# A change to a kernel

A Trainium2 kernel in raw Bass. Each change is traced through the code before it is run; then its result is given, and at the end why.

## The inputs

From the reference program:

~~~python
D_MODEL = 1024
BATCH = 1
SEQ = 256
DEPTH = 2
GRID_W = 64
CTX_LEN = 256
HEAD_DIM = 64
MLA_HEADS = D_MODEL // (2 * HEAD_DIM)
MLA_Q_RANK = 3 * D_MODEL // 8
MLA_KV_RANK = D_MODEL // 4
MLA_NOPE = HEAD_DIM
MLA_ROPE = HEAD_DIM // 2
MLA_QK = MLA_NOPE + MLA_ROPE
MLA_V = HEAD_DIM
NA_HEADS = D_MODEL // (2 * HEAD_DIM)
NA_WIN_ROWS = 8
NA_WIN_COLS = 16
D_IN = MLA_Q_RANK + MLA_KV_RANK + MLA_ROPE + 3 * NA_HEADS * HEAD_DIM
ROPE_THETA = 10000.0
Q_BLOCK = 128
CONV_WIDTH = 31
PEER_HEADS = 8
PEER_N_KEYS = 128
PEER_N_EXPERTS = PEER_N_KEYS * PEER_N_KEYS
PEER_TOPK = 16
PEER_KEY_DIM = 256
PEER_TOKEN_BLOCK = 128
EPS = 1e-6
CHUNK = 64
RMS_EPS = 1e-6
D_FF = 2816
DA_HEADS = 4
DA_HEAD_DIM = 64
DA_V_DIM = 2 * DA_HEAD_DIM
DA_WIDTH = DA_HEADS * DA_V_DIM
ML_HEADS = 4
ML_QK_DIM = 64
ML_V_DIM = 128
ML_WIDTH = ML_HEADS * ML_V_DIM
ML_CONV = 4
ML_QK_COLS = 2 * ML_HEADS * ML_QK_DIM
MIX_WIDTH = DA_WIDTH + ML_WIDTH
SPLIT_IDX = tuple(int(s) for s in np.cumsum(COLS)[:-1])
def setup_inputs(seed=0):
    out = dict(first_inputs(seed))
    for name, value in second_inputs(seed + 1).items():
        if name != "x":
            out[name + "_2"] = value
    return out
def setup_inputs(seed=0):
    import zlib
    import numpy as np
    out = dict(_drawn_inputs(seed))
    spreads = {}
    factors = {'g_norm1': 2.741,
     'mla_g_qa': 8.0,
     'mla_g_kva': 4.627,
     'mla_g_q': 8.0,
     'mla_g_k': 8.0,
     'na_g_q': 8.0,
     'na_g_k': 8.0,
     'na_rpb': 6.724,
     'conv_b_pw1': 18.234,
     'conv_b_ln': 8.297,
     'ml_conv_b_2': 7.95,
     'g_norm2': 3.027,
     'conv_b_dw': 8.0,
     'conv_g_ln': 2.979,
     'conv_b_pw2': 3.104}
    for name, (base, spread) in spreads.items():
        noise = np.random.default_rng([zlib.crc32(name.encode()), seed]).standard_normal(out[name].shape)
        drawn = base * np.exp(spread * noise) if base else spread * noise
        out[name] = jnp.asarray(drawn.astype(out[name].dtype))
    for name, factor in factors.items():
        out[name] = (out[name] * factor).astype(out[name].dtype)
    return out
~~~

## The kernel

This version passes the check below. Parts that the changes do not touch are left out, as marked.

~~~python
import itertools
import math
from collections import namedtuple
from contextlib import ExitStack
import numpy as np
import concourse.bass as bass
from concourse import mybir
F32 = mybir.dt.float32
F32R = mybir.dt.float32r
U32 = mybir.dt.uint32
ALU = mybir.AluOpType
ACT = mybir.ActivationFunctionType
# ... lines 13 to 16 left out
T = 256
TB = T // P
S2 = 2 * T
GRID_W = 64
H = 8
NOPE, ROPE = 64, 32
QK = NOPE + ROPE
# ... lines 24 to 45 left out
ROW_RING, MOD_ROWS = 7, 80
# ... lines 47 to 95 left out
    at, out = 0, {}
# ... lines 97 to 106 left out
def constants():
    at, out = 0, {}
    for name, n in [("ident", P), ("ones", P), ("zeros", P), ("pair", P), ("iota", P), ("rot_da", P),
                    ("rot_mla", ROPE), ("sel", ML_H * P), ("eps", 1), ("eps4", 1), ("fold", 2), ("token", WAVE),
# ... lines 111 to 122 left out
class Plan:
# ... lines 124 to 132 left out
    def rotate(pos, uses, period, times, among):
# ... lines 134 to 136 left out
        out = [Use(u, uses[u] + units[:k].count(u) + 1, per[u]) for k, u in enumerate(units)]
# ... lines 138 to 152 left out
    def products(self, period, times=1, tiles=None):
# ... lines 154 to 156 left out
        for k, u in enumerate(uses):
# ... lines 158 to 164 left out
        for b in range(BANKS):
            own = [k for k, o in enumerate(out) if o.bank == b and not o.on_tile]
# ... lines 167 to 170 left out
    def product(self, tile=None):
        return self.products(1, 1, [tile])[0]
NHEADNORM = 5
def block_of(l, wave):
    return [b for b, c in enumerate(QUERY_COLS[l]) if c.start <= WAVE * wave < c.stop][0]
def gather_order():
    order = {"pe": {}, "act": {}, "dve": {}}
    def put(what, *which, **beats):
        for engine, beat in beats.items():
# ... lines 180 to 201 left out
    for b, base in enumerate(CONV_BEATS):
# ... lines 203 to 207 left out
        for i, c in enumerate(PW1_ORDER):
            put("pw1", b, c, pe=glu + GLU_STEP * i, act=glu + GLU_STEP * i + 2, dve=glu + GLU_STEP * i + 3)
        first_tap = glu + GLU_STEP * PW1_ORDER.index(TAPPED[0]) + 3
        for n, c in enumerate(TAPPED):
# ... lines 212 to 216 left out
        for n, group in enumerate(DIRECT):
            first = glu + GLU_STEP * max(PW1_ORDER.index(c) for c in group) + 3 + n * DIRECT_BEATS
            for i, part in enumerate(range(0, TAPS, DIRECT_PART)):
# ... lines 220 to 255 left out
S0 num3 S1 sub2 S2 T0 S3 sub3 T1 O0 S4 T2 out4 S5 T3 O1 out5 S6 T4 out6 S7 T5 O2 sub0 out7 T6 T7 O3
# ... lines 257 to 284 left out
def make_plan():
# ... lines 286 to 289 left out
    def ada_products(part, tiles, banks, turn_bank):
        before, plan.bank_set = plan.bank_set, banks
        rows = plan.products(len(tiles) // 4, 1, tiles[3::4])
# ... lines 293 to 327 left out
    a["rope_q"] = [plan.product() for _ in range(4)]
    hn(4)
    a["rope_k"] = [plan.product() for _ in range(4)]
# ... lines 331 to 381 left out
    def ffn(f):
# ... lines 383 to 386 left out
        a["gu"] = plan.products(2, 11)
# ... lines 388 to 407 left out
def bass_two_blocks(nc, stream, mod_rows_in, c_rows, x_cols, ctx_cols, cols_in, const_in, tab_attn, tab_mix, rpb_windows, keys_in, kept_in, gain_rows,
                    experts, out):
    plan, PL = make_plan()
    exp_scale_m = QK ** -0.5
    exp_scale_n = NOPE ** -0.5
    with ExitStack() as ctx:
        def sb(name, shape, dt=F32):
            return ctx.enter_context(nc.sbuf_tensor(name, shape, dt))
        def sem(name):
            return ctx.enter_context(nc.semaphore(name))
# ... lines 418 to 457 left out
            for name, n in sizes:
                got[name] = arena[:, at:at + n]
                at += n
            assert at <= T * NKEY, at
            return got
        A = carve([("a2", KC * S2), ("ctx", KC * T), ("cq", 3 * T), ("ckv", 2 * S2), ("kr", S2),
                   ("qn", 4 * T), ("kn", 4 * S2), ("vn", 4 * S2), ("qm", H * T), ("km", H * S2), ("vm", 4 * S2),
                   ("tab", 2 * T + TB * T), ("nb", TB * H * T), ("oT", KC * T), ("pt", 2 * 4 * T), ("spare", D)])
        mod_flat = mod_rows[:, :, :].rearrange("p q n -> p (q n)")
        a2 = A["a2"].rearrange("p (c t) -> p c t", c=KC)
        ctx_t = A["ctx"].rearrange("p (c t) -> p c t", c=KC)
        cq = A["cq"].rearrange("p (c t) -> p c t", c=3)
        ckv = A["ckv"].rearrange("p (c t) -> p c t", c=2)
        kr = A["kr"]
        qn = A["qn"].rearrange("p (c t) -> p c t", c=4)
        kn = A["kn"].rearrange("p (c t) -> p c t", c=4)
        vn = A["vn"].rearrange("p (b n) -> p b n", b=4)
        qm = A["qm"].rearrange("p (h t) -> p h t", h=H)
        km = A["km"].rearrange("p (h t) -> p h t", h=H)
        vm = A["vm"].rearrange("p (b n) -> p b n", b=4)
        cos_m, sin_m = A["tab"][:, 0:T], A["tab"][:, T:2 * T]
        na_mask = A["tab"][:, 2 * T:].rearrange("p (b k) -> p b k", b=TB)
        nb = A["nb"].rearrange("p (b r h k) -> p b r h k", b=TB, r=T // GRID_W, h=H)
        oT = A["oT"].rearrange("p (c t) -> p c t", c=KC)
        hn_buf = [sq[:, :], sq[:, :], sq[:, :], A["a2"][:, 0:KC * T], sq[:, :]]
# ... lines 483 to 488 stand in the diff
        R = carve([("keys", 2 * H * NKEY), ("hb", 2 * D), ("q", 2 * H * T), ("s", 2 * 2 * NKEY), ("s2", 2 * NKEY),
                   ("tv", 2 * TOPK), ("ti", 2 * TOPK), ("tf", 2 * TOPK), ("cand", 2 * TOPK * TOPK),
                   ("bv", TOPK), ("bp", TOPK), ("ab", 4 * TOPK), ("res", 2 * TOPK), ("inv", 1),
                   ("idx", PICKS), ("gate", PICKS), ("raw", PICKS), ("act", PICKS),
                   ("diag", DIAGS * WAVE), ("y", HALF), ("uv", ARENA_PAIRS * 2 * D),
                   ("pad", KC * (T + TAPS - 1)), ("acc", KC * P), ("sqr", KC * WIDEST), ("sg", 2 * WIDEST),
                   ("tmp", 2 * P), ("taps", TAP_DIAGS * P)])
        sub_keys = R["keys"].rearrange("p (m n) -> p m n", m=2 * H)
        h_rows = R["hb"].rearrange("p (b n) -> p b n", b=2)
        pq = R["q"].rearrange("p (m t) -> p m t", m=2 * H)
        score = R["s"].rearrange("p (r e k) -> p r e k", r=2, e=2)
        score2 = R["s2"].rearrange("p (e k) -> p e k", e=2)
        top_v = R["tv"].rearrange("p (e k) -> p e k", e=2)
        top_i = R["ti"].bitcast(U32).rearrange("p (e k) -> p e k", e=2)
        top_f = R["tf"].rearrange("p (e k) -> p e k", e=2)
        cand, cand2, best, best_p = R["cand"][:, 0:TOPK * TOPK], R["cand"][:, TOPK * TOPK:], R["bv"], R["bp"].bitcast(U32)
        ab_u = R["ab"][:, 0:2 * TOPK].bitcast(U32).rearrange("p (e k) -> p e k", e=2)
        ab_f = R["ab"][:, 2 * TOPK:4 * TOPK].rearrange("p (e k) -> p e k", e=2)
        eq = R["cand"].rearrange("p (e k a) -> p e k a", e=2, k=TOPK)
        pick = R["res"].rearrange("p (e k) -> p e k", e=2)
        expert = R["idx"].bitcast(U32)
        gate, act_raw, act_out = R["gate"], R["raw"], R["act"]
        diag = R["diag"].rearrange("p (r n) -> p r n", r=DIAGS)
        y_wave = R["y"]
        folded = R["y"][:, 0:2 * P].rearrange("p (e c t) -> p e c t", e=2, c=4)
# ... lines 514 to 535 left out
        pw_tmp = R["tmp"].rearrange("p (b t) -> p b t", b=2)
# ... lines 537 to 562 left out
        heads = [(P, A["qn"], NOPE, "na_g_q"), (P, A["kn"], NOPE, "na_g_k"), (QK, A["qm"][0:QK, :], QK, "g_q"),
                 (QK, A["km"][0:QK, 0:4 * S2], QK, "g_k"), (QK, A["km"][0:QK, 4 * S2:8 * S2], QK, "g_k")]
        halves = lambda a: [a[:, 0:D], a[:, D:2 * D]]
        c_row = mod_flat[:, 0:D]
        row_ring = halves(A["oT"]) + halves(A["pt"]) + [A["spare"], mod_flat[:, D:2 * D], A["ctx"][:, D:2 * D]]
# ... lines 568 to 576 left out
        A_BASE = {key: KC * place for place, key in enumerate(BLOCKS)}
# ... lines 578 to 592 left out
        consts_loaded = sem("consts_loaded")
        cols_first = sem("cols_first")
        cond_zero = sem("cond_zero")
        bias_loaded = sem("bias_loaded")
        table_loaded = sem("table_loaded")
        dve_order = sem("dve_order")
        cond_ready = sem("cond_ready")
        mod_turned = sem("mod_turned")
        c_row_loaded = sem("c_row_loaded")
        c_row_ready = sem("c_row_ready")
        row_landed = [sem(f"row_landed{r}") for r in range(ROW_RING)]
        row_dot = sem("row_dot")
        held_loaded = sem("held_loaded")
        kept_loaded = [sem(f"kept_loaded{i}") for i in range(KEPT + 2)]
        squares_ready = sem("squares_ready")
        scaled_ready = sem("scaled_ready")
        normed_ready = sem("normed_ready")
        a_ready = sem("a_ready")
        chunk_added = sem("chunk_added")
        chunk_squared = sem("chunk_squared")
        late_added = sem("late_added")
        root_log = sem("root_log")
        latent_sq = sem("latent_sq")
        latent_normed = sem("latent_normed")
        vn_ready = sem("vn_ready")
# ... lines 618 to 624 stand in the diff
        probs_ready = sem("probs_ready")
        logits_ready = sem("logits_ready")
        gate_exp = sem("gate_exp")
        keys_loaded = sem("keys_loaded")
        rows_ready = sem("rows_ready")
        expert_ready = sem("expert_ready")
        pair_landed = [sem(f"pair_landed{r}") for r in range(PAIR_RING)]
        dot_done = sem("dot_done")
        gelu_done = sem("gelu_done")
        diag_ready = sem("diag_ready")
        v_used = sem("v_used")
        y_copied = sem("y_copied")
        gate_set = sem("gate_set")
        block_squared = sem("block_squared")
        act_ready = sem("act_ready")
        gate_summed = sem("gate_summed")
        up_summed = sem("up_summed")
        w_ready = sem("w_ready")
        sig_ready = sem("sig_ready")
        glu_tanh = sem("glu_tanh")
        half_bias_ready = sem("half_bias_ready")
        biases_ready = sem("biases_ready")
        conv_ready = sem("conv_ready")
        tap_diag = sem("tap_diag")
        tap_used = sem("tap_used")
# ... lines 650 to 685 left out
        def wait_product(eng, pr, i=0, back=0):
            sems = tile_done if pr.on_tile else bank_ready
            eng.wait_ge(sems[pr.unit], pr.ready_per * i + (pr.ready - back * pr.ready_per))
        def wait_taken(eng, pr, i=0):
# ... lines 690 to 706 left out
        FEEDS = {k: 8 * (j + 1) for j, k in enumerate(NORM_KEYS)}
# ... lines 708 to 731 left out
        def _(sp):
# ... lines 733 to 738 left out
            def run_loads(loads):
                k = 0
                while k < len(loads):
                    if isinstance(loads[k][0], list):
                        uses, times, first = loads[k]
                        with sp.Fori(0, times) as i:
                            for q, u in enumerate(uses):
# ... lines 746 to 774 left out
            for at, step in plan.marks + [(n_tiles, None)]:
# ... lines 776 to 782 left out
                elif step == "out":
                    wait_product(sp, PL["attn"]["vm"][3])
                    sp.wait_ge(row_dot, MOD_ROWS)
# ... lines 786 to 796 left out
                sp.wait_ge(rows_added, TB * (len(BLOCKS) - 1) + b + 1)
                sp.dma_start(out[:, b, :], h_tok[:, b, :]).then_inc(stored, 16)
            sp.wait_ge(stored, 16 * TB)
        @block.gpsimd
        def _(pool):
            def weight_rows(first, end):
                for k in range(first, end):
                    if k == 6:
                        pool.wait_ge(scaled_ready, FEEDS["ctx"])
                    if k >= ROW_RING:
                        pool.wait_ge(row_dot, k - ROW_RING + 1)
                    pool.dma_start(row_ring[k % ROW_RING], mod_rows_in[k]).then_inc(row_landed[k % ROW_RING], 16)
            def attn():
                pool.wait_ge(mod_turned, 4)
                pool.dma_start(c_row, c_rows).then_inc(c_row_loaded, 16)
                weight_rows(0, SPREAD_AT)
                wait_taken(pool, PL["attn"]["kr"])
                pool.tensor_copy(km[NOPE:QK, :, :], kr[NOPE:QK, :].unsqueeze(1).to_broadcast([ROPE, H, S2])) \
                    .then_inc(kr_spread, 1)
                pool.wait_ge(bias_loaded, 16 * T // GRID_W)
                pool.wait_ge(table_loaded, 16)
                pool.wait_ge(kr_spread, 1)
                for b in range(TB):
                    weight_rows(SPREAD_AT if b == 0 else BIAS_AT[b - 1], BIAS_AT[b])
                    if b:
                        pool.wait_ge(nb_ready, b)
# ... lines 823 to 828 stand in the diff
                        pool.wait_ge(expert_ready, k // TOPK + 1)
                    if k >= PAIR_RING:
                        pool.wait_ge(v_used, k - PAIR_RING + 1)
                    if k == ARENA_PAIRS:
                        wait_product(pool, PL["gather", 0]["late", KC - 1])
                    at = k % PICKS
                    pool.indirect_dma_start(
                        out=pair_of(k), out_offset=None, in_=experts[k // PICKS],
                        in_offset=bass.IndirectOffsetOnAxis(ap=expert[:, at:at + 1], axis=0)) \
                        .then_inc(pair_landed[k % PAIR_RING], 16)
            for name, k in phases:
                if name == "attn":
                    attn()
                elif name == "gather":
                    gather()
        @block.scalar
        def _(act):
            act.dma_start(h_res[:, :, :], x_cols).then_inc(x_loaded, 16)
            act.dma_start(con[:, :], const_in).then_inc(consts_loaded, 16)
            act.dma_start(ctx_t, ctx_cols).then_inc(ctx_loaded, 16)
            act.dma_start(cols[:, COLS_FIRST:NCOL], cols_in[:, COLS_FIRST:NCOL]).then_inc(consts_loaded, 16)
            def load_tables():
                n_rows = T // GRID_W
                act.dma_start(A["tab"], tab_attn).then_inc(table_loaded, 16)
                for r in range(n_rows):
                    half = slice(GRID_W * (r % 2), GRID_W * (r % 2 + 1))
# ... lines 855 to 863 left out
            def ada(part):
# ... lines 865 to 872 left out
                square_input(A["ctx"], "ctx")
# ... lines 874 to 877 left out
            def square_input(src, key):
                act.activation(sq[:, :], src, ACT.Square).then_inc(squares_ready, 1)
# ... lines 880 to 977 left out
            def copy_product(pr, dst, src, i=0):
                wait_product(act, pr, i)
                taken(act.activation(dst, src, ACT.Copy), pr)
            def attn():
                pl = PL["attn"]
                shift("lat", lambda c: a2[:, c, 0:T], lambda c: mod[:, 0, c, 0:1])
                shift("ctx", lambda c: a2[:, c, T:S2], lambda c: mod[:, 0, c, 1:2])
# ... lines 985 to 992 left out
                copy_product(pl["kr"], kr[NOPE:QK, :], bank(pl["kr"])[NOPE:QK, :])
                wait_taken(act, pl["kr"])
                act.activation(sq[:, 0:3 * T], A["cq"], ACT.Square).then_inc(latent_sq, 1)
                act.activation(sq[:, 3 * T:3 * T + 2 * S2], A["ckv"], ACT.Square).then_inc(latent_sq, 1)
# ... lines 997 to 1000 left out
                def head_square(j):
                    rows, src = heads[j][0:2]
                    if j in (1, 2, 4):
                        act.wait_ge(head_normed, (0, 1, 2, 0, 3)[j])
                    act.activation(hn_buf[j][0:rows, 0:src.shape[-1]], src, ACT.Square).then_inc(head_sq, 1)
                def head_root(j):
                    rows, src, width = heads[j][0:3]
                    for c, pr in enumerate(pl["hn"][j]):
# ... lines 1009 to 1019 left out
                for j in range(4):
                    pr = pl["qup"][j]
                    copy_product(pr, qm[0:QK, 2 * j:2 * j + 2, :],
                                 bank(pr)[0:QK, :].rearrange("p (h t) -> p h t", h=2))
                wait_taken(act, pl["qup"][3])
                head_square(2)
                for h in range(H):
                    copy_product(pl["kup"][h], km[0:NOPE, h, :], bank(pl["kup"][h])[0:NOPE, :])
# ... lines 1028 to 1056 left out
            def gather():
# ... lines 1058 to 1079 left out
                def rows(v):
                    if v >= 2:
                        act.wait_ge(dot_done, WAVE_PICKS * (v - 1))
                    for half, pr in enumerate(pl["rows", v]):
# ... lines 1084 to 1375 left out
        def _(pe):
# ... lines 1377 to 1406 left out
            def sum_squares(pr, src, n, key=None, rows=P, ones=None):
                claim(pr)
                for k in range(n):
                    ins = pe.matmul(bank(pr)[0:rows, 0:src(k).shape[-1]], ones if ones is not None else const("ones"),
                                    src(k), start=(k == 0), stop=(k == n - 1))
# ... lines 1412 to 1423 left out
            def ada_block(part, q, i=0):
# ... lines 1425 to 1427 left out
                for m, t in enumerate(tiles[4 * q:4 * q + 4]):
# ... lines 1429 to 1457 left out
            def turn(pr, pieces):
                claim(pr)
                for dst, src, rows in pieces:
                    ins = pe.transpose(dst, src, const("ident", slice(0, rows), 0, rows))
                finish(ins, pr)
            def attn():
                pl = PL["attn"]
                def head_sums(j):
                    rows, src, width = heads[j][0:3]
                    pe.wait_ge(head_sq, j + 1)
                    for c, pr in enumerate(pl["hn"][j]):
                        ones = const("ones", slice(0, rows), 0, rows) if width == QK else const("pair")
# ... lines 1470 to 1473 left out
                for m, t in enumerate(pl["t_cq"]):
# ... lines 1475 to 1479 left out
                for m, t in enumerate(pl["t_ckv"]):
# ... lines 1481 to 1485 left out
                linear(t, bank(pr)[NOPE:QK, :], both, b=ROPE).then_inc(tile_done[t.unit], 1)
                for m, t in enumerate(pl["t_qn"]):
# ... lines 1488 to 1492 left out
                sum_squares(pl["sum_ckv"], lambda k: sq[:, 3 * T + k * S2:3 * T + (k + 1) * S2], 2)
                for m, t in enumerate(pl["t_kn"]):
# ... lines 1495 to 1498 left out
                for m, t in enumerate(pl["t_vn"]):
# ... lines 1500 to 1512 left out
                for j in range(4):
                    pr = pl["qup"][j]
                    claim(pr)
                    for e in range(2):
                        h = 2 * j + e
                        for k, t in enumerate(pl["t_qup"]):
                            ins = pe.matmul(bank(pr)[0:QK, T * e:T * (e + 1)],
                                            weights[:, t.unit, QK * h:QK * (h + 1)], cq[:, k, :],
# ... lines 1521 to 1527 left out
                for h in range(H):
                    pr = pl["kup"][h]
                    claim(pr)
                    for k, t in enumerate(pl["t_kvup"]):
                        ins = pe.matmul(bank(pr)[0:NOPE, :], kept[t.at][:, P * h:P * h + NOPE], ckv[:, k, :],
                                        start=(k == 0), stop=(k == 1))
                    finish(ins, pr)
                head_sums(2)
                for b in range(4):
                    pr = pl["vm"][b]
                    claim(pr)
                    for k, t in enumerate(pl["t_kvup"]):
                        ins = pe.matmul(bank(pr), ckv[:, k, P * b:P * (b + 1)],
                                        kept[t.at].rearrange("p (h n) -> p h n", h=H)[:, :, NOPE:P],
                                        start=(k == 0), stop=(k == 1))
                    finish(ins, pr)
                def rope(products, src):
                    for c, pr in enumerate(products):
                        claim(pr)
                        finish(pe.matmul(bank(pr)[NOPE:QK, :], const("rot_mla", slice(NOPE, QK)), src(c),
                                         start=True, stop=True), pr)
                pe.wait_ge(vn_ready, 4)
                head_sums(3)
                pe.wait_ge(head_normed, 3)
                rope(pl["rope_q"], lambda c: qm[NOPE:QK, 2 * c:2 * c + 2, :])
                head_sums(4)
                pe.wait_ge(head_normed, 4)
                rope(pl["rope_k"][0:2], lambda c: km[NOPE:QK, 2 * c:2 * c + 2, 0:T])
                pe.wait_ge(head_normed, 5)
                rope(pl["rope_k"][2:4], lambda c: km[NOPE:QK, 2 * c + 4:2 * c + 6, 0:T])
                for what, i in pl["order"]:
                    pr = pl[what, i]
# ... lines 1560 to 1566 stand in the diff
                        else:
                            rows = slice(64 * (h % 2), 64 * (h % 2) + 64)
                            q, k = qn[rows, (h - H) // 2, P * qb:P * (qb + 1)], kn[rows, (h - H) // 2, :]
                        finish(pe.matmul(bank(pr), q, k, start=True, stop=True), pr)
                    elif what == "T":
                        pe.wait_ge(probs_ready, i + 1)
                        turn(pr, [(bank(pr)[:, P * k:P * (k + 1)], probs[:, i % AHEAD, P * k:P * (k + 1)], P)
                                  for k in range(4)])
                    else:
                        wait_taken(pe, pl["T", 4 * i + 3])
                        claim(pr)
                        v, hh = (vm, 2 * i) if 2 * i < H else (vn, 2 * i - H)
                        for k in range(4):
                            for e in range(2):
                                ins = pe.matmul(bank(pr)[64 * e:64 * (e + 1), 0:T],
                                                v[:, k, 64 * (hh + e):64 * (hh + e + 1)],
                                                p_turn[(2 * i + e) % 4][:, k, :], start=(k == 0), stop=(k == 3),
                                                skip_group_check=True)
                        finish(ins, pr)
                wait_taken(pe, pl["O", H - 1])
                for m, pr in enumerate(pl["out"]):
                    claim(pr)
                    finish(out_columns(m, bank(pr)[:, 0:P], block_cols[0]), pr)
                    if m:
                        sum_chunk(PL["gather", 0]["norm"], "first", m - 1)
                sum_chunk(PL["gather", 0]["norm"], "first", KC - 1)
            def turn_rows(s, products, chunks):
                for pr in products:
                    claim(pr)
                if s:
                    for _ in range(SEAM_PRODUCTS):
                        pe.matmul(bank(products[3]), const("ident"), con[:, 0:HALF], start=True, stop=True)
                for b in range(TB):
# ... lines 1600 to 1602 left out
                    for j, pr in enumerate(products):
                        for i, c in enumerate(chunks(j)):
# ... lines 1605 to 1628 left out
            def y_rows_of(tb, half, o, b, start):
                at = slice(P * tb, P * (tb + 1))
                cut = slice(HALF * half, HALF * (half + 1))
                for n, (v, w) in enumerate(((v_hi, w_hi), (v_lo, w_hi), (v_hi, w_lo))):
# ... lines 1633 to 1642 left out
            def last_matrices(pl, i, outs, counts, gated_before):
                for n, o in enumerate(outs):
# ... lines 1645 to 1650 left out
                for n, o in enumerate(outs):
                    for half in range(2):
                        y_rows_of(1, half, o, n, False).then_inc(part_used, 1)
            def gather():
# ... lines 1655 to 1689 left out
                def rows(v):
# ... lines 1691 to 1693 left out
                    for half, pr in enumerate(pl["rows", v]):
# ... lines 1695 to 1725 left out
                def pw1(b, c):
# ... lines 1727 to 1729 left out
                    for e, t in enumerate(pl["t", "pw1", b, c]):
# ... lines 1731 to 1814 left out
            def mix(l):
# ... lines 1816 to 1843 left out
                def rope(c):
                    pr = pl["rope", c]
                    wait_taken(pe, pl["z", 2 * c])
                    wait_taken(pe, pl["z", 2 * c + 1])
                    claim(pr)
                    finish(pe.matmul(bank(pr), const("rot_da"), z[:, 2 * c:2 * c + 2, :], start=True, stop=True), pr)
# ... lines 1850 to 1854 left out
                def values_of(what, y0):
                    def part(m):
                        o = MIX_SPLIT.index((what, m))
                        for j in range(2):
# ... lines 1859 to 1861 left out
                            for b in range(TB):
                                at = slice(P * b, P * (b + 1))
                                for n, (a, w) in enumerate(((a_hi, w_hi), (a_lo, w_hi), (a_hi, w_lo))):
# ... lines 1865 to 1895 left out
                def scores(i):
# ... lines 1897 to 1899 left out
                    for c, pr in enumerate((pl["S", i], pl["S_second", i])):
# ... lines 1901 to 1937 left out
                steps = {"gate": gate, "z": project, "rope": rope, "u": gate_turn, "vl": values_of("vl", 2),
# ... lines 1939 to 1946 left out
        def _(dve):
            order = {"n": 0, "i": None, "per": 0}
            def link(ins):
                ins.then_inc(dve_order, 1)
                order["n"] += 1
                n = order["n"]
                dve.wait_ge(dve_order, n if order["i"] is None else order["i"] * order["per"] + n)
# ... lines 1954 to 1961 left out
            def gains(part):
                l = ADA_PARTS[part][0]
                for k, m, e, g in ([(0, 8, 0, "g_norm1"), (1, 8, 1, "g_norm1")], [(2, 32, 0, "g_norm2")],
                                   [(3, 8, 0, "g_norm1")], [(4, 32, 0, "g_norm2")])[part]:
                    ins = dve.scalar_tensor_tensor(out=gain[:, k, :], in0=mod[:, l, m:m + 8, e], scalar=1.0,
                                                   in1=col(g, 8 * l, 8), op0=ALU.add, op1=ALU.mult)
                link(ins)
            def ada(part):
# ... lines 1970 to 1973 left out
                bias = col("b_ada", 48 * l + first, n).unsqueeze(2).to_broadcast([P, n, 2])
                ins = dve.tensor_tensor(mod[:, l, first:first + n],
                                        bank(pr)[:, 0:2 * n].rearrange("p (m e) -> p m e", e=2), bias, ALU.add)
# ... lines 1977 to 1979 left out
            def row_dots(first, end):
                if first == 0:
                    dve.wait_ge(c_row_ready, 1)
                for k in range(first, end):
# ... lines 1984 to 1986 left out
                    dve.scalar_tensor_tensor(out=tile, in0=tile, scalar=1.0, in1=c_row, op0=ALU.mult, op1=ALU.mult,
                                             accum_out=mod[:, l, m, 0:1]).then_inc(row_dot, 1)
            def add_bias(l, first, n):
                link(dve.tensor_tensor(mod[:, l, first:first + n, 0], mod[:, l, first:first + n, 0],
                                       col("b_ada", 48 * l + first, n), ALU.add))
            def ada_rows(part):
                l, first, end = ADA_PARTS[part]
                first, n = 4 * first, 4 * (end - first)
                dve.wait_ge(row_dot, sum(ROW_TILES[0:part]))
# ... lines 1996 to 2051 left out
            def post_rows(s):
# ... lines 2053 to 2057 left out
                for b in range(TB):
                    dve.wait_ge(row_sq, TB * (2 * s + 1) + b + 1)
                    link(dve.tensor_tensor(gained[:, b, :], y_tok(b), gains_post[:, s, :], ALU.mult))
                    dve.wait_ge(rows_rooted, TB * (2 * s + 1) + b + 1)
                    dve.scalar_tensor_tensor(out=h_tok[:, b, :], in0=gained[:, b, :], scalar=row_root[:, 3, b:b + 1],
                                             in1=h_tok[:, b, :], op0=ALU.mult, op1=ALU.add).then_inc(rows_added, 1)
            def apply_norm(key, pr, src, g, dst, signal):
                r = inverse(key, pr)
                for c in range(KC):
                    dve.scalar_tensor_tensor(out=dst(c), in0=src(c), scalar=g(c), in1=r, op0=ALU.mult,
                                             op1=ALU.mult).then_inc(signal, 1)
            def attn():
                pl = PL["attn"]
                apply_norm("lat", pl["norm"][0], lambda c: h_res[:, c, :], lambda c: gain[:, 0, c:c + 1],
                           lambda c: a2[:, c, 0:T], scaled_ready)
                apply_norm("ctx", pl["norm"][1], lambda c: ctx_t[:, c, :], lambda c: gain[:, 1, c:c + 1],
                           lambda c: a2[:, c, T:S2], scaled_ready)
                row_dots(0, 24)
                for pr, r, src, n, g in ((pl["sum_cq"], rstd[:, 0, :], cq, 3, "g_qa"),
                                         (pl["sum_ckv"], kv_rstd, ckv, 2, "g_kva")):
                    wait_taken(dve, pr)
                    for c in range(n):
                        ins = dve.scalar_tensor_tensor(out=src[:, c, :], in0=src[:, c, :], scalar=col(g, c), in1=r,
                                                       op0=ALU.mult, op1=ALU.mult)
                    ins.then_inc(latent_normed, 1)
                rows_of = lambda n: slice(0, n)
                q_gain = small[:, 224:226]
                dve.tensor_scalar(q_gain[:, 0:1], col("na_g_q"), exp_scale_n, None, ALU.mult)
                link(dve.tensor_scalar(q_gain[:, 1:2], col("g_q"), exp_scale_m, None, ALU.mult))
                def head_apply(j):
                    rows, src, width, g = heads[j]
                    gain_col = q_gain[rows_of(rows), j // 2:j // 2 + 1] if j in (0, 2) else col(g, rows=rows_of(rows))
                    for pr_c, pr in enumerate(pl["hn"][j]):
                        part = slice(512 * pr_c, 512 * (pr_c + 1))
                        r = hn_buf[j][0:rows, part]
                        wait_taken(dve, pr)
                        ins = dve.scalar_tensor_tensor(out=src[:, part], in0=src[:, part],
                                                       scalar=gain_col, in1=r, op0=ALU.mult,
# ... lines 2096 to 2114 stand in the diff
                head_apply(1)
                ada_rows(1)
                row_dots(46, 74)
                dve.wait_ge(table_loaded, 16)
# ... lines 2119 to 2131 stand in the diff
                    pr = pl["S", i]
                    wait_product(dve, pr)
                    if h < H:
                        dve.reduce_max(neg_max[:, i:i + 1], bank(pr), AX_X, negate=True).then_inc(max_ready, 1)
                    else:
                        s = shifted[:, i % AHEAD, :]
                        by_row = lambda x: x[:, 0:T].rearrange("p (r k) -> p r k", k=GRID_W)
                        link(dve.tensor_tensor_reduce(by_row(s), by_row(bank(pr)), nb[:, qb, :, h - H, :], -1.0, HIGHEST,
                                                      ALU.add, ALU.min, raw_max[:, i:i + 1]))
                        taken(dve.tensor_tensor_reduce(s[:, T:S2].rearrange("p (b n) -> p b n", b=2),
                                                       bank(pr)[:, T:S2].rearrange("p (b n) -> p b n", b=2),
                                                       const("zeros").unsqueeze(1).to_broadcast([P, 2, P]), -1.0,
                                                       raw_max[:, i:i + 1], ALU.add, ALU.min, neg_max[:, i:i + 1]), pr)
                        wait_taken(dve, pr)
                        dve.sem_inc(max_ready, 1)
                def normalise(i):
                    if i < 2 * H:
                        wait_taken(dve, pl["S", i])
                    else:
                        dve.wait_ge(exp_ready, i - 2 * H + 1)
                    link(dve.reciprocal(row_sum[:, i:i + 1], row_sum[:, i:i + 1]))
                    dve.tensor_scalar(probs[:, i % AHEAD, :], probs[:, i % AHEAD, :], row_sum[:, i:i + 1], None,
                                      ALU.mult).then_inc(probs_ready, 1)
                for i in range(SOFTMAX_AHEAD):
                    row_max(i)
                for i in range(4 * H):
# ... lines 2158 to 2160 left out
                for m, pr in enumerate(pl["out"]):
                    wait_product(dve, pr)
                    x = h_res[:, m, block_cols[0]]
                    taken(dve.scalar_tensor_tensor(out=x, in0=bank(pr)[:, 0:P], scalar=mod[:, 0, 16 + m, 0:1],
                                                   in1=x, op0=ALU.mult, op1=ALU.add), pr)
                wait_taken(dve, pl["out"][7])
            def gather():
                pl = PL["gather", 0]
                def normed(key, pr):
                    part = norm_cols[key]
                    dve.tensor_tensor(a_in[:, :, part], h_res[:, :, part],
                                      inverse(key, pr).unsqueeze(1).to_broadcast([P, KC, width(part)]),
                                      ALU.mult).then_inc(normed_ready, 1)
                def top16(rows):
                    for values, scratch, top, index in rows:
                        ins = dve.max(top[:, 0:8], values)
                    link(ins)
# ... lines 2178 to 2181 left out
                    link(ins)
                    for values, scratch, top, index in rows:
                        ins = dve.max(top[:, 8:16], scratch)
                    link(ins)
                    for values, scratch, top, index in rows:
                        ins = dve.max_index(index[:, 8:16], top[:, 8:16], scratch)
                    link(ins)
                def choose(c, part):
# ... lines 2190 to 2194 left out
                    if part == 1:
                        dve.tensor_copy(top_f, top_i)
                        link(dve.tensor_tensor(cand.rearrange("p (i j) -> p i j", i=TOPK),
                                               top_v[:, 0, :].unsqueeze(2).to_broadcast([P, TOPK, TOPK]),
                                               top_v[:, 1, :].unsqueeze(1).to_broadcast([P, TOPK, TOPK]), ALU.add))
                        top16([(cand, cand2, best, best_p)])
                        dve.tensor_tensor(gate[:, TOPK * at:TOPK * (at + 1)], best, best[:, 0:1].to_broadcast([P, TOPK]),
# ... lines 2202 to 2204 left out
                    link(dve.tensor_scalar(ab_u[:, 1], best_p, 15, None, ALU.bitwise_and))
                    link(dve.tensor_copy(ab_f, ab_u))
                    link(dve.tensor_tensor(eq.rearrange("p e k a -> p (e k) a"),
                                           const("iota", a=0, b=TOPK).unsqueeze(1).to_broadcast([P, 2 * TOPK, TOPK]),
                                           R["ab"][:, 2 * TOPK:4 * TOPK].unsqueeze(2).to_broadcast([P, 2 * TOPK, TOPK]),
                                           ALU.is_equal))
                    link(dve.tensor_tensor(eq, eq, top_f.unsqueeze(2).to_broadcast([P, 2, TOPK, TOPK]), ALU.mult))
                    link(dve.reduce_sum(pick, eq, AX_X))
                    dve.scalar_tensor_tensor(out=expert[:, TOPK * at:TOPK * (at + 1)], in0=pick[:, 0],
                                             scalar=float(NKEY), in1=pick[:, 1], op0=ALU.mult,
                                             op1=ALU.add).then_inc(expert_ready, 1)
                def settle(c):
# ... lines 2217 to 2219 left out
                    link(dve.reduce_sum(R["inv"], part, AX_X))
                    link(dve.reciprocal(R["inv"], R["inv"]))
                    if c >= 2:
                        dve.wait_ge(diag_ready, TOPK * (c - 1))
                    dve.scalar_tensor_tensor(out=gated[:, c % 2], in0=part.unsqueeze(2).to_broadcast([P, TOPK, WAVE]),
                                             scalar=R["inv"], in1=const("token").unsqueeze(1).to_broadcast([P, TOPK, WAVE]),
# ... lines 2226 to 2237 left out
                def late(m):
# ... lines 2239 to 2242 left out
                    dve.scalar_tensor_tensor(out=x, in0=bank(pr)[:, P * (m % 4):P * (m % 4 + 1)],
                                             scalar=mod[:, 0, 16 + m, 0:1], in1=x, op0=ALU.mult,
                                             op1=ALU.add).then_inc(late_added, 1)
# ... lines 2246 to 2260 left out
                def fold(v):
# ... lines 2262 to 2266 left out
                    scale = mod[:, l, 40:48, 0].rearrange("p (e c) -> p e c", e=2).unsqueeze(3)
                    link(dve.tensor_tensor(folded, sums, scale.to_broadcast([P, 2, 4, WAVE]), ALU.mult))
                    x = h_res[:, :, tokens].rearrange("p (e c) t -> p e c t", e=2)
                    taken(dve.tensor_tensor(x, x, folded, ALU.add), pr)
# ... lines 2271 to 2273 left out
                def pw1(b, c):
# ... lines 2275 to 2279 left out
                    ins = dve.scalar_tensor_tensor(out=padded[:, c, first:first + size], in0=bank(pr)[:, 0:size],
                                                   scalar=col("b_pw1", c), in1=sig[:, n % 2, 0:size], op0=ALU.add,
# ... lines 2282 to 2286 left out
                def direct(b, n, part):
                    chunks, out_cols = DIRECT[n], OUT_COLS[b]
                    for j in range(part, min(TAPS, part + DIRECT_PART)):
                        for c in chunks:
# ... lines 2291 to 2293 left out
                            if j == 0:
                                ins = dve.tensor_scalar(to, x, w, col("b_dw", c), ALU.mult, ALU.add)
                            else:
                                dve.wait_ge(tap_done, tapped[0] - len(chunks) + 1)
                                ins = dve.scalar_tensor_tensor(out=to, in0=x, scalar=w, in1=to, op0=ALU.mult,
                                                               op1=ALU.add)
                            ins.then_inc(tap_done, 1)
                            tapped[0] += 1
                def mean(b):
# ... lines 2303 to 2306 left out
                    taken(dve.scalar_tensor_tensor(out=part, in0=bank(pr)[:, 0:n].unsqueeze(1).to_broadcast([P, KC, n]),
                                                   scalar=-1.0 / D, in1=part, op0=ALU.mult, op1=ALU.add), pr)
                    wait_taken(dve, pr)
                    dve.sem_inc(centred, 1)
                def spread(b):
# ... lines 2312 to 2314 left out
                    dve.tensor_tensor(part, part, rstd[:, 0, OUT_COLS[b]].unsqueeze(1).to_broadcast([P, KC, n]),
                                      ALU.mult).then_inc(centred, 1)
                def pw2(b, m):
                    n = width(OUT_COLS[b])
                    pr = pl["pw2", b, m]
                    tmp = pw_tmp[:, m % 2, 0:n]
                    wait_taken(dve, pr)
                    x = h_res[:, m, OUT_COLS[b]]
                    dve.tensor_tensor(x, x, tmp, ALU.add).then_inc(chunk_added, 1)
# ... lines 2324 to 2388 left out
            def mix(l):
# ... lines 2390 to 2399 left out
                tmp = small[:, 96:224].rearrange("p (g n) -> p g n", g=2)
                link(dve.tensor_tensor(tmp, lam[:, :, 0, :], lam[:, :, 1, :], ALU.mult))
                dve.reduce_sum(small[:, 32:34], tmp, AX_X).then_inc(lam_sum, 1)
# ... lines 2403 to 2405 left out
                def gate_parts():
# ... lines 2407 to 2409 left out
                    dve.tensor_scalar(g(0), bank(pr)[rows, 0:T], col("b_i", l, rows=rows), None, ALU.add)
                    taken(dve.tensor_scalar(g(1), bank(pr)[forget, 0:T], col("b_f", l, rows=forget), None, ALU.add), pr)
# ... lines 2412 to 2415 left out
                    link(dve.memset(g(5), 1.0))
                def gate_sums():
                    dve.wait_ge(gate_ln, l + 1)
                    link(dve.tensor_tensor(g(4), g(4), g(3), ALU.subtract))
                    link(dve.tensor_tensor_scan(g(3), g(5), g(4), 0.0, ALU.mult, ALU.add))
                    link(dve.tensor_tensor(g(6), g(0), g(3), ALU.subtract))
                    link(dve.tensor_tensor_scan(g(9), g(6), g(6), 0.0, ALU.max, ALU.max))
# ... lines 2423 to 2425 left out
                def tap(d):
                    for c in range(4):
                        if d == 0:
                            wait_taken(dve, pl["z", 8 + c])
                            ins = dve.tensor_scalar(conv[:, c, :], z[:, 8 + c, :], col("ml_w", 16 * l + 4 * c + 3),
                                                    col("ml_b", 4 * l + c), ALU.mult, ALU.add)
                        else:
                            ins = dve.scalar_tensor_tensor(out=conv[:, c, d:T], in0=z[:, 8 + c, 0:T - d],
                                                           scalar=col("ml_w", 16 * l + 4 * c + 3 - d),
                                                           in1=conv[:, c, d:T], op0=ALU.mult, op1=ALU.add)
                    if d < ML_TAPS - 1:
                        link(ins)
                    else:
                        ins.then_inc(ml_conv, 1)
                def rotate(c):
                    pr = pl["rope", c]
                    tmp = da_rt[:, c % 2]
                    x = z[:, 2 * c:2 * c + 2, :]
                    wait_product(dve, pr)
                    taken(dve.tensor_tensor(tmp, bank(pr).rearrange("p (c t) -> p c t", c=2),
                                            sin_d.unsqueeze(1).to_broadcast([P, 2, T]), ALU.mult), pr)
                    link(dve.tensor_tensor(x, x, cos_d.unsqueeze(1).to_broadcast([P, 2, T]), ALU.mult))
                    wait_taken(dve, pr)
                    ins = dve.tensor_tensor(x, x, tmp, ALU.add)
# ... lines 2450 to 2455 left out
                dve.scalar_tensor_tensor(out=neg_lam, in0=small[:, 35:36], scalar=-lam_init,
                                         in1=small[:, 34:35], op0=ALU.add, op1=ALU.subtract)
                mix_low(l, 4)
                dve.wait_ge(gate_e, l + 1)
                dve.tensor_scalar(g(2), g(2), 1.0, None, ALU.add).then_inc(gate_e1, 1)
# ... lines 2461 to 2483 left out
                def row_max(i):
# ... lines 2485 to 2488 left out
                    for c, part in enumerate((pr, second)):
                        ins = dve.tensor_tensor_reduce(shift[:, c, :], bank(part)[:, 0:T], da_mask[:, i % TB, :], -exp_scale_n,
                                                       HIGHEST, ALU.add, ALU.min, da_stat[:, i % AHEAD, 2 + c:3 + c])
# ... lines 2492 to 2495 left out
                def difference(i):
                    st = da_stat[:, i % AHEAD]
                    dve.wait_ge(da_exp, 8 * l + i + 1)
                    link(dve.reciprocal(st[:, 4:6], st[:, 4:6]))
                    dve.tensor_scalar(st[:, 6:7], st[:, 5:6], neg_lam, None, ALU.mult)
                    link(dve.tensor_scalar(da_dif[:, i % AHEAD, :], da_pr[:, i % AHEAD, 0, :], st[:, 4:5], None, ALU.mult))
                    dve.scalar_tensor_tensor(out=da_dif[:, i % AHEAD, :], in0=da_pr[:, i % AHEAD, 1, :], scalar=st[:, 6:7],
                                             in1=da_dif[:, i % AHEAD, :], op0=ALU.mult, op1=ALU.add) \
                        .then_inc(da_probs, 1)
                def chunk_arguments(h):
                    pr = pl["spread", h]
                    wait_product(dve, pr)
                    dve.tensor_tensor(ml_arg[:, h % 2], bank(pr)[:, 0:T].unsqueeze(1).to_broadcast([P, TB, T]),
                                      causal, ALU.add).then_inc(ml_arg_ready, 1)
# ... lines 2510 to 2518 left out
                def chunk_head(h):
# ... lines 2520 to 2522 left out
                    link(dve.tensor_tensor(den, bank(pr)[:, T:2 * T], ml_emn[:, h % 2, :], ALU.max))
                    link(dve.scalar_tensor_tensor(out=den, in0=bank(pr)[:, T:2 * T], scalar=-1.0, in1=den,
                                                  op0=ALU.mult, op1=ALU.max))
                    link(dve.reciprocal(den, den))
                    taken(dve.tensor_tensor(y_t[:, DA_H + h, :], bank(pr)[:, 0:T], den, ALU.mult), pr)
                def pair_norm(c):
# ... lines 2529 to 2533 left out
                    if c >= 2:
                        link(ins)
# ... lines 2536 to 2596 left out
    at = [0]
# ... lines 2598 to 2611 left out
    for first in (672, 1184):
# ... lines 2613 to 2664 left out
    one = lambda v: v.reshape(-1, 1)
# ... lines 2666 to 2690 left out
def shape_constants():
# ... lines 2692 to 2706 left out
    put("rot_mla", rotation(ROPE), NOPE)
# ... lines 2708 to 2715 left out
    inv = (1.0 / (THETA ** (np.arange(ROPE // 4, dtype=np.float32) / (ROPE // 4)))).astype(np.float32)
    ang = np.concatenate([row[:, None] * inv, column[:, None] * inv], axis=1).T
    tab_attn = np.zeros((P, 2 * T + TB * T), np.float32)
    for half in range(2):
        rows = slice(NOPE + half * ROPE // 2, NOPE + (half + 1) * ROPE // 2)
        tab_attn[rows, 0:T] = np.cos(ang)
        tab_attn[rows, T:2 * T] = np.sin(ang)
    first = np.clip(t % GRID_W - WIN_COLS // 2, 0, GRID_W - WIN_COLS)[:, None]
# ... lines 2724 to 2779 left out
~~~

## The check

Each version is built for the chip and then run in the instruction-level simulator with its race detector on. The run must end, and the outputs must be finite and agree with the reference within bounds. A version can fail by a data race, a semaphore race, a deadlock, NaN or inf, wrong values, a read of memory that it has not written, or a refusal by the build. The simulator fills memory that was never written with NaN and refuses most reads of bytes that still belong to an earlier tile. The race detector takes semaphore waits and drains, with what follows from them, as order. Queue order serves between TensorE's matmuls and transposes, except in the row-tile case below; on another engine it does not order a compute instruction's write after an earlier compute instruction's read, whatever the distance. It also counts as data races, when nothing orders them, two engines on one PSUM bank and 32-partition quadrant, reads included; two matmuls from different row tiles of one tiling mode into one bank and quadrant; and two Pool instructions in which different Q7 cores both read or both write the same 16 partitions, the cores being counted from each operand's start partition. A wait on an engine's compute instruction covers its earlier compute instructions. Most reads of SBUF or PSUM bytes last written under another tensor's name are refused, padding included.

## Change 1, to the kernel above

~~~diff
--- before.py
+++ after.py
@@ -483,6 +483,8 @@
         probs = A["a2"][:, 0:AHEAD * S2].rearrange("p (b k) -> p b k", b=AHEAD)
         shifted = A["a2"][:, AHEAD * S2:2 * AHEAD * S2].rearrange("p (b k) -> p b k", b=AHEAD)
         rope_tmp = A["ctx"][:, 0:S2]
+        rope_cos = [A["spare"][NOPE:QK, S2 * i:S2 * (i + 1)].rearrange("p (h t) -> p h t", h=2) for i in range(2)]
+        rope_parts = [lambda c: qm[NOPE:QK, 2 * c:2 * c + 2, :], lambda c: km[NOPE:QK, 2 * c:2 * c + 2, 0:T]]
         kv_rstd = A["ctx"][:, S2:2 * S2]
         p_turn = [A[name][:, 4 * T * e:4 * T * (e + 1)].rearrange("p (k t) -> p k t", k=4)
                   for name in ("ctx", "pt") for e in range(2)]
@@ -618,7 +620,8 @@
         kr_spread = sem("kr_spread")
         head_sq = sem("head_sq")
         head_normed = sem("head_normed")
-        rope_done = sem("rope_done")
+        rope_cos_ready = sem("rope_cos_ready")
+        rope_added = sem("rope_added")
         nb_ready = sem("nb_ready")
         max_ready = sem("max_ready")
         exp_ready = sem("exp_ready")
@@ -823,6 +826,14 @@
                     mask = na_mask[:, b].rearrange("p (r k) -> p r k", k=GRID_W).unsqueeze(2)
                     pool.tensor_tensor(nb[:, b], nb[:, b], mask.to_broadcast([P, T // GRID_W, H, GRID_W]), ALU.add).then_inc(nb_ready, 1)
                 weight_rows(BIAS_AT[-1], MOD_ROWS)
+                pool.wait_ge(row_dot, MOD_ROWS)
+                for n in range(8):
+                    pool.wait_ge(head_normed, 3 if n < 4 else 4 if n < 6 else 5)
+                    if n >= 2:
+                        pool.wait_ge(rope_added, n - 1)
+                    x = rope_parts[n // 4](n % 4)
+                    pool.tensor_tensor(rope_cos[n % 2], x, cos_m[NOPE:QK].unsqueeze(1).to_broadcast([ROPE, 2, T]),
+                                       ALU.mult).then_inc(rope_cos_ready, 1)
             def gather():
                 for k in range(ALL_PICKS):
                     if k % TOPK == 0:
@@ -1560,7 +1571,7 @@
                     if what == "S":
                         h, qb = i // 2, i % 2
                         if i == 0:
-                            pe.wait_ge(rope_done, 3)
+                            pe.wait_ge(rope_added, 8)
                         claim(pr)
                         if h < H:
                             q, k = qm[0:QK, h, P * qb:P * (qb + 1)], km[0:QK, h, :]
@@ -2096,19 +2107,17 @@
                                                        op1=ALU.mult)
                     ins.then_inc(head_normed, 1)
                     dve.wait_ge(head_normed, j + 1)
-                def rope(products, src):
-                    for c, pr in enumerate(products):
-                        x = src(c)
+                def rope(products, first):
+                    for n, pr in enumerate(products, first):
+                        x = rope_parts[n // 4](n % 4)
                         tmp = rope_tmp[NOPE:QK, :].rearrange("p (h t) -> p h t", h=2)
                         wait_product(dve, pr)
                         taken(dve.tensor_tensor(tmp, bank(pr)[NOPE:QK, :].rearrange("p (h t) -> p h t", h=2),
                                                 sin_m[NOPE:QK].unsqueeze(1).to_broadcast([ROPE, 2, T]), ALU.mult), pr)
-                        link(dve.tensor_tensor(x, x, cos_m[NOPE:QK].unsqueeze(1).to_broadcast([ROPE, 2, T]), ALU.mult))
                         wait_taken(dve, pr)
-                        ins = dve.tensor_tensor(x, x, tmp, ALU.add)
-                        if c < len(products) - 1:
-                            link(ins)
-                    ins.then_inc(rope_done, 1)
+                        dve.wait_ge(rope_cos_ready, n + 1)
+                        dve.tensor_tensor(x, rope_cos[n % 2], tmp, ALU.add).then_inc(rope_added, 1)
+                        dve.wait_ge(rope_added, n + 1)
                 row_dots(24, 38)
                 head_apply(0)
                 row_dots(38, 46)
@@ -2119,13 +2128,10 @@
                 head_apply(2)
                 row_dots(74, MOD_ROWS)
                 head_apply(3)
-                rope(pl["rope_q"], lambda c: qm[NOPE:QK, 2 * c:2 * c + 2, :])
-                dve.wait_ge(rope_done, 1)
+                rope(pl["rope_q"], 0)
                 head_apply(4)
-                rope(pl["rope_k"][0:2], lambda c: km[NOPE:QK, 2 * c:2 * c + 2, 0:T])
-                dve.wait_ge(rope_done, 2)
-                rope(pl["rope_k"][2:4], lambda c: km[NOPE:QK, 2 * c + 4:2 * c + 6, 0:T])
-                dve.wait_ge(rope_done, 3)
+                rope(pl["rope_k"][0:2], 4)
+                rope(pl["rope_k"][2:4], 6)
                 dve.wait_ge(nb_ready, TB)
                 def row_max(i):
                     h, qb = i // 2, i % 2
~~~

### Trace

1. The hunks in order.
- Hunk 1: `rope_cos`, two views [32, 2, 256] of `A["spare"]`, partitions 64:96, columns 0:512 and 512:1024; `rope_parts`, the views of `qm` and `km` formerly passed as lambdas.
- Hunk 2: `rope_done` is replaced by `rope_cos_ready` and `rope_added`.
- Hunk 3: Pool waits `row_dot >= 80`, then runs eight `tensor_tensor` x·cos into `rope_cos[n % 2]`, waiting on `head_normed` and `rope_added`.
- Hunk 4: PE waits `rope_added >= 8` before the first score.
- Hunk 5: VectorE `rope` loses the in-place cos multiply, waits `rope_cos_ready >= n + 1`, writes x = `rope_cos` + `tmp`, increments and waits `rope_added`.
- Hunk 6: calls with `first` = 0, 4, 6; three `rope_done` waits go.

2. Shapes and indices. `spare` has D = 1024 columns and S2 = 512, so the views end at column 1024, inside it. n = 0..3 gives `qm` heads 0:2 up to 6:8. n = 4, 5 gives `km` c = 0, 1, heads 0:4. n = 6, 7 gives c = 2, 3, heads 4:6 and 6:8; the old form 2c + 4 : 2c + 6 for c = 0, 1 gave the same heads. PE's products match these. The sum x·cos + rot·sin is unchanged. One semaphore more, no new SBUF.

3. Is `spare` free when Pool writes it? It is `row_ring[4]` (two halves of `oT`, two of `pt`, then `spare`), used for k = 4, 11, ..., 74. VectorE's `scalar_tensor_tensor(out=tile, in0=tile, ...).then_inc(row_dot, 1)` is the last user; 80 increments in all. `pool.wait_ge(row_dot, MOD_ROWS)` covers k = 74 and, through the row-landing wait of `row_dots` (lines 1984 to 1986, left out), its DMA. Same tensor `arena`, and Pool writes each slot before VectorE reads it. Other users of `spare` in left-out lines cannot be seen.

4. Pool's reads of x. `head_normed` counts one per `head_apply(j)`, in order 0 to 4. `qm` is j = 2, value 3; `km` columns 0:4·S2 (heads 0:4) is j = 3, value 4; heads 4:8 is j = 4, value 5. The waits 3, 3, 3, 3, 4, 4, 5, 5 match. `cos_m` is covered by the earlier `pool.wait_ge(table_loaded, 16)`. PE reads x at the same time, SBUF read against read on different engines.

5. VectorE's write of x. At n = 0: `wait_product` orders PE's read of x; `rope_cos_ready >= 1` orders Pool's read of x and write of slot 0. At n = 7: `>= 8`, slot 1. Only Pool increments it, one at a time in order. `tmp` is ready by `wait_taken`; its overwrite at n + 1 follows `dve.wait_ge(rope_added, n + 1)`, which takes over from the dropped `link` and the `rope_done` waits. Both inputs start at partition 64, so the quadrant hang does not apply.

6. Slot reuse. Pool n = 2 writes slot 0 after `rope_added >= 1`, VectorE's add 0, which read slot 0. n = 7 writes slot 1 after `>= 6`, add 5, which read slot 1. Write-after-read is closed by that line.

7. Can it deadlock? VectorE finishes `row_dots(74, MOD_ROWS)` before `rope`, and Pool has issued every row DMA before its loop, so 80 arrives. Pool n = 4 needs `head_normed >= 4` (given before the ropes) and `rope_added >= 3`. Pool n = 6 needs 5, from `head_apply(4)`, which VectorE runs after add 3; it needs PE `head_sums(4)`, issued after `rope_q` and independent of Pool n = 6. PE's claims wait on `taken`, which VectorE gives before its Pool wait. `nb_ready` increments precede the loop. No cycle forms. PE's wait for 8 is met only by the last add.

8. Neighbours on Pool: are consecutive new instructions ordered with each other?
- n = 0 and n = 1: between them stands only `head_normed >= 3`, long satisfied and unrelated to Pool. Unordered.
- n = 2 waits `rope_added >= 1`: add 0 followed Pool 0, so Pool 0 precedes Pool 2; Pool 1 is not covered. In general n waits on n − 2 only, so every adjacent pair is unordered, except where `head_normed` helps: n = 6 waits 5, after add 3, which covers only Pool 3.
The Trainium skill, "GPSIMD Engine Reference", warns that consecutive Pool instructions are no barrier between Q7 cores. The check counts a race where different cores both read or both write the same 16 partitions, cores counted from each operand's start partition. In all eight instructions out, x and `cos_m[NOPE:QK]` start at 64 with 32 partitions: partitions 64:80 fall to core 0 and 80:96 to core 1 in each. Same core on same partitions, so the new instructions agree among themselves. The bytes of adjacent ones are disjoint apart from the shared read of `cos_m`.

9. The instruction in front of n = 0. It is `pool.tensor_tensor(nb[:, b], nb[:, b], mask...)` for b = 1, all operands starting at partition 0 with 128 partitions, inside the same `arena`. There partitions 64:80 belong to core 4 and 80:96 to core 5; in the new instruction they belong to cores 0 and 1. Different cores read and write the same 16 partitions. Is the pair ordered? The passing code separates its own such pair, the `kr` spread from partition 64 and the first mask add, by `pool.wait_ge(kr_spread, 1)`, and the two mask adds by `pool.wait_ge(nb_ready, b)`.
- After the b = 1 add, Pool executes no wait on `nb_ready >= 2`. It issues row DMAs with `row_dot` waits, then `row_dot >= 80`, then `head_normed >= 3`.
- VectorE's only printed wait `dve.wait_ge(nb_ready, TB)` comes after the ropes, so `row_dot` and `head_normed` carry no printed knowledge of `nb_ready`.
- Could it arrive through the DMAs? Rows `BIAS_AT[-1]` to 79 are issued on Pool after the add, land, and feed `row_dot`. Issue after the add is not completion of the add; no wait on the add precedes them, and the Trainium skill, "DMA: Bandwidth & Descriptors", gives the completion semaphore meaning for DMA data only. Between these two Pool instructions the check takes waits and drains as order, not queue position.
So no printed line orders the b = 1 mask add before Pool n = 0. The bytes differ (`nb`, `na_mask` against `spare`, `qm`, `cos_m`), but the rule as stated is by partitions, not bytes.

10. Legality and the later phase. All Pool operands are fp32 SBUF, none in PSUM; the partition-64 start with a broadcast middle dim has the form of the `kr` copy, dim 0 giving the partitions. Later reuse of `spare` follows `rope_added >= 8` through PE's chain.

11. Weighing. Values, slots, counts and liveness close. One suspicion stays open: step 9, Pool's first cos multiply (cores 0, 1 on partitions 64:96) against the preceding mask add (cores 4, 5 on those partitions), with no `nb_ready >= 2` wait between. It is present on every schedule if the detector applies the rule by partition and does not credit the intervening DMAs; a pass would need one of those two escapes. The forecast is a data race at Pool n = 0.

Verdict before the run: it fails with a data race (chance of passing: 42 in 100).

### Result

The version failed with a data race.

~~~text
RaceCondition: Serialization hazard (Pool instruction with Q7 core 4 reading SBUF partitions 64-79 then Pool instruction with Q7 core 0 reading SBUF partitions 64-79): the earlier instruction is Pool instruction #59 and engine Pool is only synchronized with Pool instructions through #48 when the current instruction issues; two Q7 cores both reading, or both writing, the same 16 SBUF partitions at the same time can corrupt data and hang the Pool engine (seen on trn2 hardware). Make the Pool engine wait for the earlier instruction's completion before it issues the current one.
Earlier instruction:
I-343 :  PL TensorTensor wait:S[nb_ready]>=1 out=[dt.float32@arena_set+24832:[[32768, 128], [1, 2048]]] in=[dt.float32@arena_set+24832:[[32768, 128], [1, 2048]], dt.float32@arena_set+22528:[[32768, 128], [64, 4], [0, 8], [1, 64]]] op=AluOpType.add  update:S[nb_ready]++1
Current instruction:
I-406 :  PL TensorTensor wait:S[head_normed]>=3 out=[dt.float32@arena_set+2128128:[[32768, 32], [1, 512]]] in=[dt.float32@arena_set+2110720:[[32768, 32], [1, 512]], dt.float32@arena_set+2118912:[[32768, 32], [0, 2], [1, 256]]] op=AluOpType.mult  update:S[rope_cos_ready]++1
~~~

## Trying a fix

Step 9 found this fault. Pool instruction #59 is the `b = 1` mask add (I-343, `nb_ready`, core 4 on partitions 64-79); I-406 is cos multiply `n = 0` (core 0 there). Pool was synchronized only through #48. A completion wait, `nb_ready >= TB`, must stand on Pool before the loop.

~~~diff
--- before.py
+++ after.py
@@ -827,4 +827,5 @@
                     pool.tensor_tensor(nb[:, b], nb[:, b], mask.to_broadcast([P, T // GRID_W, H, GRID_W]), ALU.add).then_inc(nb_ready, 1)
                 weight_rows(BIAS_AT[-1], MOD_ROWS)
+                pool.wait_ge(nb_ready, TB)
                 pool.wait_ge(row_dot, MOD_ROWS)
                 for n in range(8):
~~~

The two mask adds bring `nb_ready` to `TB`, so the wait completes both before `n = 0`, and it cannot deadlock because both precede it on Pool. All eight cos multiplies start at partition 64, so their cores agree. The remaining risk is a second fault: SP's "out" step waits only for `vm[3]` and `row_dot`, and its left-out loads may overwrite `spare`, now `rope_cos`. A pass is still the likelier outcome. Chance of passing: 75 in 100.

The patched version passed the check.

The run confirms the cause: one completion wait orders the mask adds before `n = 0`, and the eight multiplies pass although no wait orders one after the one just before it; the `rope_added` waits reach back only to `n - 2`. It cures the fault, keeps the whole change and gives up only the overlap of the last mask add with the cos multiplies, which is the hazard itself. The forecast's risk over `spare` guessed at left-out loads; the check found no such fault. The patched version was not run on a chip.

## Why change 1 failed

The deciding rule is the check's: two Pool instructions in which different Q7 cores both read or both write the same 16 partitions need an order between them, by a wait or an explicit drain or what follows from them, with cores counted from each operand's start partition.

In the kernel before the change, no multiply from partition 64 followed the mask adds. Its `kr` spread from partition 64 was separated from the mask adds by `pool.wait_ge(kr_spread, 1)`.

The message says that the overlap can corrupt data and hang Pool on trn2.

The trace in hindsight. Step 9 decided it. Step 8 is false at "covers only Pool 3": `head_normed >= 5` follows add 3, which covers Pool 0 to 3; `rope_added >= 5` already covers Pool 4, so 5 and 6 stay unordered with no exception.

The failing run settles both doubts of step 11: the rule goes by partitions, not bytes, and the row DMAs give no order. The patched version passed with adjacent multiplies unordered, which bears out step 8's finding that they agree among themselves. Step 3 rested on the left-out landing wait, and step 7 on left-out `claim` and `head_sums` lines.

To carry over. When a change adds a Pool compute instruction, compare it with every other Pool compute instruction that may be in flight with it. Count the Q7 cores from each operand's start partition. Where different cores both read or both write the same 16 partitions, look for an order between the two: a wait on the earlier one's semaphore, a drain, or a wait on something that itself came after the earlier one completed. Disjoint bytes and DMAs issued in between do not order the pair.
